# A change to a kernel

A Trainium2 kernel in Tile. Each change is traced through the code before it is run; then its result is given, and at the end why.

## The inputs

From the reference program:

~~~python
D_MODEL = 1024
BATCH = 1
SEQ = 2048
DEPTH = 1
D_PLE = 256
GRID_W = 64
D_NA = D_MODEL // 2
NA_HEADS = 8
NA_HEAD_DIM = D_NA // NA_HEADS
NA_WIN_H = 8
NA_WIN_W = 16
NA_QBLOCK_W = 16
NA_KBLOCK_W = 32
NA_BIAS_H = 2 * NA_WIN_H - 1
NA_BIAS_W = 2 * NA_WIN_W - 1
D_ML = D_MODEL - D_NA
ML_HEADS = 4
ML_HEAD_DIM = D_ML // ML_HEADS
ML_CONV = 5
ML_CHUNK = 128
N_GATES = 4 * ML_HEADS
D_IN = 3 * D_NA + 4 * D_ML + N_GATES
D_MIX = D_NA + D_ML
N_GROUPS = 4
EXPERTS_PER_GROUP = 8
N_EXPERTS = N_GROUPS * EXPERTS_PER_GROUP
TOP_K = 2
D_EXPERT = 512
MOE_BLOCK = 128
EPS = 1e-6
NEG_INF = -1e30
kernel_name = 'hybrid_na2d_mlstm_hmoe_encoder'
_drawn_inputs = setup_inputs
def setup_inputs(seed: int = 0) -> dict:
    key = jax.random.key(seed)
    ks = jax.random.split(key, 26)
    f32 = jnp.float32
    def nrm(k, shape, scale):
        return jax.random.normal(k, shape, f32) * scale
    def gain(k, shape):
        return 1.0 + nrm(k, shape, 0.02)
    f_bias = jnp.linspace(3.0, 6.0, ML_HEADS, dtype=f32)
    b_gate = jnp.concatenate([
        nrm(ks[2], (DEPTH, ML_HEADS), 0.1),
        f_bias + nrm(ks[3], (DEPTH, ML_HEADS), 0.1),
        nrm(ks[4], (DEPTH, ML_HEADS), 0.1),
        f_bias + nrm(ks[5], (DEPTH, ML_HEADS), 0.1)], axis=-1)
    return {
        'x': nrm(ks[0], (BATCH, SEQ, D_MODEL), 1.0),
        'p': nrm(ks[1], (DEPTH, BATCH, SEQ, D_PLE), 1.0),
        'w_in': nrm(ks[6], (DEPTH, D_MODEL, D_IN), D_MODEL ** -0.5),
        'b_gate': b_gate,
        'conv_w': nrm(ks[7], (DEPTH, ML_CONV, 2 * D_ML), ML_CONV ** -0.5),
        'conv_b': nrm(ks[8], (DEPTH, 2 * D_ML), 0.02),
        'rpb': nrm(ks[9], (DEPTH, NA_HEADS, NA_BIAS_H, NA_BIAS_W), 0.1),
        'g_na': gain(ks[10], (DEPTH, D_NA)),
        'g_ml': gain(ks[11], (DEPTH, D_ML)),
        'w_out': nrm(ks[12], (DEPTH, D_MIX, D_MODEL), D_MIX ** -0.5),
        'g_mix': gain(ks[13], (DEPTH, D_MODEL)),
        'g_moe': gain(ks[14], (DEPTH, D_MODEL)),
        'w_route_group': nrm(ks[15], (DEPTH, D_MODEL, N_GROUPS), D_MODEL ** -0.5),
        'b_route_group': nrm(ks[16], (DEPTH, N_GROUPS), 0.01),
        'w_route_expert': nrm(ks[17], (DEPTH, D_MODEL, N_EXPERTS), D_MODEL ** -0.5),
        'b_route_expert': nrm(ks[18], (DEPTH, N_EXPERTS), 0.01),
        'w_exp_gate': nrm(ks[19], (DEPTH, N_EXPERTS, D_MODEL, D_EXPERT), D_MODEL ** -0.5),
        'w_exp_up': nrm(ks[20], (DEPTH, N_EXPERTS, D_MODEL, D_EXPERT), D_MODEL ** -0.5),
        'w_exp_down': nrm(ks[21], (DEPTH, N_EXPERTS, D_EXPERT, D_MODEL), D_EXPERT ** -0.5),
        'g_ple': gain(ks[22], (DEPTH, D_MODEL)),
        'w_ple': nrm(ks[23], (DEPTH, D_PLE, D_MODEL), D_PLE ** -0.5),
        'w_ple_gate': nrm(ks[24], (DEPTH, D_MODEL, D_MODEL), D_MODEL ** -0.5),
        'g_final': gain(ks[25], (D_MODEL,)),
    }
def setup_inputs(seed=0):
    import zlib
    import numpy as np
    out = dict(_drawn_inputs(seed))
    spreads = {}
    factors = {'conv_b': 5.146,
     'g_na': 8.677,
     'g_ml': 16.028,
     'b_route_group': 29.642,
     'b_route_expert': 15.853,
     'g_ple': 64.0,
     'g_final': 7.855,
     'g_moe': 4.965}
    for name, (base, spread) in spreads.items():
        noise = np.random.default_rng([zlib.crc32(name.encode()), seed]).standard_normal(out[name].shape)
        drawn = base * np.exp(spread * noise) if base else spread * noise
        out[name] = jnp.asarray(drawn.astype(out[name].dtype))
    for name, factor in factors.items():
        out[name] = (out[name] * factor).astype(out[name].dtype)
    return out
~~~

## The kernel

This version passes the check below. Parts that the changes do not touch are left out, as marked.

~~~python
import math
from contextlib import ExitStack
import concourse.bass as bass
import concourse.tile as tile
from concourse import mybir
from concourse._compat import with_exitstack
F32 = mybir.dt.float32
R32 = mybir.dt.float32r
BF16 = mybir.dt.bfloat16
I32 = mybir.dt.int32
AF = mybir.ActivationFunctionType
OP = mybir.AluOpType
AX = mybir.AxisListType
PSUM = bass.MemoryType.PSUM
DRAM = bass.MemoryType.DRAM
S = 2048
D = 1024
EPS = 1e-6
NEG = -1e30
CONV = 5
def bcast_rows(ap, n, parts=128, off=0):
    return bass.AP(tensor=ap.tensor, offset=ap.offset + off, ap=[[0, parts], [1, n]])
# ... lines 23 to 29 left out
):
# ... lines 31 to 34 left out
    dpool = ctx.enter_context(tc.tile_pool(name="scratch", bufs=1, space=DRAM))
    cpool = ctx.enter_context(tc.tile_pool(name="consts", bufs=1))
    q_s = dpool.tile([8, 128, S], F32, name="q_s")
    kh_s = dpool.tile([8, 64, S], F32, name="kh_s")
    kl_s = dpool.tile([8, 64, S], F32, name="kl_s")
    v_s = dpool.tile([S, 512], F32, name="v_s")
    qk_s = dpool.tile([1024, S], F32, name="qk_s")
    vm_s = dpool.tile([S, 512], F32, name="vm_s")
    so_s = dpool.tile([S, 512], F32, name="so_s")
    N2, N3 = 10, 3
    NB = 32 + N2 + N3
    NOV = 26
    NT = NB + NOV
    y_s = dpool.tile([2 * S + NT * 128, D], F32, name="y_s")
    ji = cpool.tile([128, 128], I32, name="ji")
    nc.gpsimd.iota(ji, pattern=[[1, 128]], base=0, channel_multiplier=-1)
    ident = cpool.tile([128, 128], F32, name="ident")
    nc.vector.tensor_scalar(ident, ji, 0.0, None, op0=OP.is_equal)
    bg = cpool.tile([128, 16], F32, name="bg")
    nc.sync.dma_start(bg, bcast_rows(b_gate, 16))
    g_i = cpool.tile([128, 2, 4, 16], F32, name="g_i")
    g_f = cpool.tile([128, 2, 4, 16], F32, name="g_f")
    def tok(c):
        return slice(c * 128, c * 128 + 128)
    def rsqrt(pool, ss, n, w):
        v = pool.tile([128, w], F32, name="rs_v")
        nc.vector.tensor_scalar(v, ss, -0.5 / n, -0.5 * EPS, op0=OP.mult, op1=OP.add)
        ri = pool.tile([128, w], I32, name="rs_i")
        nc.vector.tensor_scalar(ri, v.bitcast(I32), 0x7fffffff, 1, op0=OP.bitwise_and, op1=OP.logical_shift_right)
        nc.vector.tensor_scalar(ri, ri, -1, 0x5f3759df - (1 << 22), op0=OP.mult, op1=OP.add)
        r = pool.tile([128, w], F32, name="rs_r")
        t = pool.tile([128, w], F32, name="rs_t")
# ... lines 67 to 76 left out
    def rms_scale(pool, src, n, sq):
        ss = pool.tile([128, 1], F32, name="ss")
        nc.scalar.activation(sq, src, AF.Square, accum_out=ss)
        return rsqrt(pool, ss, n, 1)
    def split(hi, lo, src, sc=1.0):
        nc.scalar.activation(hi, src, AF.Copy, scale=sc)
        if isinstance(sc, float) and sc == 1.0:
            nc.vector.tensor_tensor(lo, src, hi.bitcast(F32), op=OP.subtract)
        else:
            nc.vector.scalar_tensor_tensor(lo, src, sc, hi.bitcast(F32), op0=OP.mult, op1=OP.subtract)
    def sb(stack, name, bufs, side=None):
        return stack.enter_context(tc.tile_pool(name=name, bufs=bufs, side=side, reuse_waits="tile"))
    def psb(stack, name, bufs, side=None):
        return stack.enter_context(tc.tile_pool(name=name, bufs=bufs, space=PSUM, side=side, reuse_waits="tile"))
    RW = 1088
    rp_s = dpool.tile([8, 128, RW], F32, name="rp_s")
    yn_s = dpool.tile([S, 512], F32, name="yn_s")
    nm_s = dpool.tile([128, 128], F32, name="nm_s")
    wi_s = dpool.tile([128, 128], F32, name="wi_s")
    kn_s = dpool.tile([S, 512], F32, name="kn_s")
    cb_s = dpool.tile([16, 128, 516], F32, name="cb_s")
    h_s = dpool.tile([S, D], F32, name="h_s")
    t_s = dpool.tile([S, D], F32, name="t_s")
    ple_s = dpool.tile([S, D], F32, name="ple_s")
    KC0 = (0, 8, 24, 32)
    CT = (0, 1, 1, 2)
    RB = ((0, 0, 12, 0), (8, 4, 16, -4), (16, 12, 16, -4), (24, 20, 12, -4))
    u_c = cpool.tile([128, 8, 16], F32, name="u_c")
    ws_c = cpool.tile([128, 8, 16], F32, name="ws_c")
    gd_c = cpool.tile([128, 8, 16], F32, name="gd_c")
    dcb = cpool.tile([128, 8, 16], F32, name="dcb")
    logit = cpool.tile([128, 16, 36], F32, name="logit")
    rev = cpool.tile([128, 128], F32, name="rev")
    ones = cpool.tile([128, 128], F32, name="ones")
    def gate_prep(gp, gps):
        j2 = gp.tile([128, 128], I32, name="j2", tag="g_b")
# ... lines 113 to 115 left out
        def T(nm, tag=None):
            return gp.tile([128, 128], F32, name=nm, tag=tag or nm)
        def P(shape):
            return gps.tile(shape, F32, name="gps", tag="mm")
        def local(src, nm):
            ps = P([128, 128])
            v = src.rearrange("p d h c -> p (d h c)")
            nc.tensor.matmul(ps[0:64], v[:, 0:64], ident, start=True, stop=True)
            nc.tensor.matmul(ps[64:128], v[:, 64:128], rev, start=True, stop=True)
            t = T(nm)
            nc.vector.tensor_copy(t, ps)
            return t
# ... lines 128 to 150 left out
        cm = gp.tile([128, 1], F32, name="g_cm")
# ... lines 152 to 158 left out
        row = gp.tile([1, 2, 8, 16], F32, name="g_row")
        nc.vector.tensor_copy(row.rearrange("p a b c -> p a (b c)"), pr)
        mrow = gp.tile([1, 8, 17], F32, name="g_mr")
# ... lines 162 to 164 left out
        mp_ = gp.tile([1, 8, 16], F32, name="g_mp")
# ... lines 166 to 170 left out
        mc = gp.tile([128, 1], F32, name="g_mc")
        nc.vector.tensor_copy(mc, pc)
        M = T("g_M", "g_e")
# ... lines 174 to 190 left out
        def turned(src):
            ps = P([128, 128])
            nc.tensor.transpose(ps, src, ident)
            t = gp.tile([128, 128], F32, name="g_t", bufs=2)
            nc.vector.tensor_copy(t, ps)
            return t
# ... lines 197 to 211 left out
    def na_phase(wk, psc):
        v_r = v_s.rearrange("(r c) d -> r c d", c=64)
        qhs, kls = [], []
        for i in range(2):
            qhs.append(wk.tile([128, 512], R32, name=f"qh{i}", bufs=1))
            kls.append(wk.tile([128, 1280], R32, name=f"kl{i}", bufs=1))
            nc.gpsimd.dma_start(qhs[i][64:128, :], na_hot[i])
        gna = wk.tile([128, 512], F32, name="gna", bufs=1)
# ... lines 220 to 223 left out
        def prep(u):
# ... lines 225 to 229 left out
            if h % 4 == 0 and j == 0:
                vL = []
                for rg in range(5):
                    r_ = K0 + 4 * rg
                    vL.append([])
                    for cb in range(4):
                        t = wk.tile([128, 256], F32, name="vL", tag="vL", bufs=22)
# ... lines 237 to 240 left out
            if h % 4 == 0:
                cur["o"] = dict(cur["o"])
                cur["o"][j] = wk.tile([128, 4, 256], F32, name="o_all", bufs=3)
            if j == 0:
                kd = wk.tile([128, 1280], R32, name="kd")
# ... lines 246 to 251 left out
                bt = wk.tile([128, 528], F32, name="bt")
# ... lines 253 to 256 left out
            qt = wk.tile([128, 512], R32, name="qt")
# ... lines 258 to 260 left out
            mn = wk.tile([128, 4], F32, name="mn", bufs=3)
            sm = wk.tile([128, 4], F32, name="sm", bufs=3)
            return cur["k"] + (cur["v"], cur["o"][j], qt, qh, mn, sm)
        def score(u, cb, t):
# ... lines 265 to 271 left out
            sc = psc.tile([128, 512], F32, name="sc")
# ... lines 273 to 276 left out
            pt = wk.tile([128, 512], F32, name="pt", tag="pt", bufs=3)
# ... lines 278 to 283 left out
        def turn_p(u, cb, pt):
            pr, hg, h, j = units[u]
            nch = RB[pr * 2 + j][2] // 4
            tp = psc.tile([128, 4, 128], F32, name="tp")
            for c in range(nch):
                nc.tensor.transpose(tp[:, c, :], pt[:, c * 128:(c + 1) * 128], ident)
            pT = wk.tile([128, 4, 128], F32, name="pT")
            if cb % 2:
                nc.vector.tensor_copy(pT[:, :nch, :], tp[:, :nch, :])
            else:
                nc.scalar.activation(pT[:, :nch, :], tp[:, :nch, :], AF.Copy)
            return pT
        def weigh_v(u, cb, pT, t, po):
# ... lines 297 to 305 left out
            if cb == 3:
                rs = wk.tile([128, 4, 1], F32, name="rs")
# ... lines 308 to 311 left out
        def steps():
            T = {0: prep(0)}
            P, Q, O = {}, {}, {}
            n = len(units) * 4
            for i in range(n + 2):
# ... lines 317 to 325 left out
                if 2 <= i:
                    u, cb = divmod(i - 2, 4)
                    if cb == 0:
                        O[u] = psc.tile([128, 4, 64], F32, name="po", bufs=1)
# ... lines 330 to 332 left out
        def finish(o_all, r0, hg):
            ss = wk.tile([128, 4, 4], F32, name="ss_o")
            for cp in range(2):
                sq = wk.tile([128, 8, 64], F32, name="sq_o", tag="pt", bufs=3)
# ... lines 337 to 346 left out
            for cb in range(4):
                nc.gpsimd.dma_start(yv[r0:r0 + 8, cb * 16:cb * 16 + 16, hg * 256:hg * 256 + 256], o_all[:, cb, :])
        yv = yn_s.rearrange("(r c) d -> r c d", c=64)
        return steps()
    FILL = 8 * 512
    def drain(g):
        for _ in g:
            pass
    def pull(g, n=1):
        for _ in range(n):
            if next(g, self_) is self_:
                return False
        return True
# ... lines 360 to 362 left out
    with ExitStack() as ph:
        apool = sb(ph, "a_act", 2)
        epool = sb(ph, "a_ev", 2)
        pmm = psb(ph, "a_mm", 3)
        gml = epool.tile([128, 512], F32, name="gml", bufs=1)
        cw = epool.tile([128, CONV, 8], F32, name="cw", bufs=1)
        cb_ = epool.tile([128, 8], F32, name="cb_", bufs=1)
        tail = epool.tile([128, 8, 4], F32, name="tail", bufs=1)
        wpools = []
        def load_w(c0, w, sc=1.0):
            wpool = wpools[-1]
            pieces = []
            for k0 in range(0, 8, 2):
                raw = wpool.tile([128, 2, w], F32, name="w_raw", tag="w_raw", bufs=3)
                nc.sync.dma_start(raw, w_in[k0 * 128:(k0 + 2) * 128, c0:c0 + w].rearrange("(k p) c -> p k c", p=128))
                hi = wpool.tile([128, 2, w], R32, name="w_hi", tag="w_hi")
                lo = wpool.tile([128, 2, w], R32, name="w_lo", tag="w_lo")
                split(hi, lo, raw, sc)
                pieces.append((hi, lo))
            return pieces
        aT = {}
        def norm_block(xpool, ptp, b):
            hi = apool.tile([128, 8, 512], R32, name="a_hi", tag="a_hi")
            lo = apool.tile([128, 8, 512], R32, name="a_lo", tag="a_lo")
            aT[b] = (hi, lo)
            for t in range(4):
                r0 = b * 512 + t * 128
                xt = xpool.tile([128, D], F32, name="xt")
                nc.sync.dma_start(xt, x[r0:r0 + 128, :])
                xn = xpool.tile([128, D], F32, name="xn")
                r = rms_scale(xpool, xt, D, xn)
                nc.vector.scalar_tensor_tensor(xn, xt, r, gm, op0=OP.mult, op1=OP.mult)
                for k0 in (0, 4):
                    tp = ptp.tile([128, 4, 128], F32, name="tp")
                    for k in range(4):
                        nc.tensor.transpose(tp[:, k, :], xn[:, (k0 + k) * 128:(k0 + k + 1) * 128], ident)
                    split(hi[:, k0:k0 + 4, t * 128:(t + 1) * 128], lo[:, k0:k0 + 4, t * 128:(t + 1) * 128], tp)
        def group(ps, pairs):
            n = len(pairs)
            cols, c = 0, ps.shape[1]
            for i, (l_, r_) in enumerate(pairs):
                nc.tensor.matmul(ps, l_, r_, start=(i == 0), stop=(i == n - 1))
                cols += c
                if cols >= FILL and i < n - 1:
                    cols = 0
                    yield
        def col_group(W, ct, b):
            hi, lo = aT[b]
            ps = pmm.tile([128, 512], F32, name="mm")
            sl = slice(ct * 128, ct * 128 + 128)
            pairs = []
            for k in range(8):
                wh, wl = (w_[:, k % 2, sl] for w_ in W[k // 2])
                pairs += [(wh, hi[:, k, :]), (wh, lo[:, k, :]), (wl, hi[:, k, :])]
            yield from group(ps, pairs)
            return ps
        def row_group(W, w, b, t):
            hi, lo = aT[b]
            ps = pmm.tile([128, 512], F32, name="mm")
            sl = slice(t * 128, t * 128 + 128)
            pairs = []
            for k in range(8):
                wh, wl = (w_[:, k % 2, :w] for w_ in W[k // 2])
                pairs += [(hi[:, k, sl], wh), (hi[:, k, sl], wl), (lo[:, k, sl], wh)]
            yield from group(ps[:, :w], pairs)
            return ps
        def do_qk(W, u, b, pool, is_k):
            for ct in range(2):
                h0 = u * 4 + ct * 2
                ps = yield from col_group(W, ct, b)
                eh = pool.tile([128, 512], R32, name="eh")
                el = pool.tile([128, 512], R32, name="el")
                if is_k:
                    split(eh, el, ps)
                else:
                    perm = "p (c i j) -> p i c j"
                    split(eh.rearrange(perm, c=4, i=8), el.rearrange(perm, c=4, i=8),
                          ps.rearrange("p (i c j) -> p i c j", c=4, i=8))
                tk = slice(b * 512, b * 512 + 512)
                for j in range(2):
                    pr = slice(j * 64, j * 64 + 64)
                    dh, dl = (kh_s[h0 + j], kl_s[h0 + j]) if is_k else (q_s[h0 + j, 0:64], q_s[h0 + j, 64:128])
                    nc.scalar.dma_start(dh[:, tk], eh.bitcast(F32)[pr])
                    nc.gpsimd.dma_start(dl[:, tk], el.bitcast(F32)[pr])
                yield
        def do_v(W, u, b):
            for t in range(4):
                ps = yield from row_group(W, 256, b, t)
                ev = epool.tile([128, 512], F32, name="ev")
                nc.scalar.activation(ev[:, :256], ps[:, :256], AF.Copy)
                r0 = b * 512 + t * 128
                nc.scalar.dma_start(v_s[r0:r0 + 128, u * 256:u * 256 + 256], ev[:, :256])
                yield
        def do_vog(W, u, b):
            c0 = u * 260
            for t in range(4):
                ps = yield from row_group(W, 260, b, t)
                ev = epool.tile([128, 512], F32, name="ev")
# ... lines 461 to 479 left out
        held = []
        def natural_k(left=0):
            while len(held) > left:
                h, t0, n, acc = held.pop(0)
                for j0 in (0, 512):
                    m = min(n - j0, 512)
                    if m <= 0:
                        continue
                    full, rest = divmod(m, 128)
                    tp = pmm.tile([128, 4, 128], F32, name="mm")
                    kt = epool.tile([128, 4, 128], F32, name="ev")
                    for j in range(0, m, 128):
                        w = min(128, m - j)
                        nc.tensor.transpose(tp[0:w, j // 128, :], acc[:, j0 + j:j0 + j + w], ident)
                    hs = slice(h * 128, h * 128 + 128)
                    r0 = t0 + j0
                    if full:
                        nc.scalar.activation(kt[:, :full, :], tp[:, :full, :], AF.Copy)
                        nc.scalar.dma_start(kn_s[r0:r0 + full * 128, hs].rearrange("(j p) e -> p j e", p=128),
                                            kt[:, :full, :])
                    if rest:
                        nc.scalar.activation(kt[0:rest, full, :], tp[0:rest, full, :], AF.Copy)
                        nc.scalar.dma_start(kn_s[r0 + full * 128:r0 + m, hs], kt[0:rest, full, :])
        def do_mqk(W, u, b):
            for ct in range(2):
                c = u * 2 + ct
                z = epool.tile([128, 520], F32, name="z")
# ... lines 507 to 520 left out
                acc = epool.tile([128, 520], F32, name="acc")
# ... lines 522 to 532 left out
                if c >= 4:
                    held.append((c - 4, t0, n, acc))
                yield
        with ExitStack() as p0:
            wpools.append(sb(p0, "a_w0", 8))
            xpool = sb(p0, "a_x", 2)
            ptp = psb(p0, "a_tp", 2)
            gm = xpool.tile([128, D], F32, name="gm", bufs=1)
            nc.sync.dma_start(gm, bcast_rows(g_mix, D))
            def unit(kind, u):
                if kind == "q":
                    return load_w(u * 256, 256, 0.125), lambda W, b: do_qk(W, u, b, xpool, False)
                if kind == "k":
                    return load_w(512 + u * 256, 256), lambda W, b: do_qk(W, u, b, xpool, True)
                if kind == "v":
                    return load_w(1024 + u * 256, 256), lambda W, b: do_v(W, u, b)
                if kind == "g":
                    return load_w(2560 + u * 260, 260), lambda W, b: do_vog(W, u, b)
                return load_w(1536 + u * 256, 256), lambda W, b: do_mqk(W, u, b)
            def run(units, blocks):
                us = [unit(*u) for u in units]
                for b in blocks:
                    for W, f in us:
                        drain(f(W, b))
            def late(units, blocks):
                us = [unit(*units[0])]
                for i in range(len(units)):
                    if i + 1 < len(units):
                        us.append(unit(*units[i + 1]))
                    W, f = us[i]
                    for b in blocks:
                        yield from f(W, b)
            norm_block(xpool, ptp, 0)
            Wq = unit("q", 0)
            norm_block(xpool, ptp, 1)
            nc.sync.dma_start(gml, bcast_rows(g_ml, 512))
            for j in range(CONV):
# ... lines 570 to 573 left out
            rt = xpool.tile([8, 26, 32], F32, name="xt")
            nc.vector.memset(rt, 0.0)
            nc.sync.dma_start(rt[:, 5:20, 0:31], rpb[0])
            for i in range(8):
                nc.sync.dma_start(bass.AP(tensor=rp_s.tensor, offset=rp_s.offset + i * (16 * RW + 32),
                                          ap=[[128 * RW, 8], [RW + 1, 16], [1, 832]]),
                                  rt.rearrange("h (o a) b -> h o (a b)", o=1).to_broadcast([8, 16, 832]))
            for b in (0, 1):
                drain(Wq[1](Wq[0], b))
            for u in (("q", 1), ("k", 0), ("k", 1), ("v", 0), ("v", 1), ("g", 0), ("g", 1), ("g", 2), ("g", 3),
                      ("m", 0), ("m", 1)):
                run([u], (0, 1))
            run([("m", 2), ("m", 3)], (0, 1))
            natural_k()
            norm_block(xpool, ptp, 2)
            norm_block(xpool, ptp, 3)
            run([("q", 0), ("q", 1)], (2, 3))
            for u in (("k", 0), ("k", 1), ("v", 0), ("v", 1)):
                run([u], (2, 3))
        gw = sb(ph, "g_w", 1)
        wpools.append(sb(ph, "a_w1", 6))
        nas = na_phase(sb(na, "n_w", 2, "right"), psb(na, "n_sc", 2, "right"))
        with tc.manual_schedule(engines={mybir.EngineType.PE}):
            fill = late([("g", 3), ("g", 0), ("g", 1), ("g", 2)] + [("m", u) for u in (2, 3, 0, 1)], (2, 3))
            gate = gate_prep(gw, pmm)
            n = 0
            while pull(fill):
# ... lines 601 to 603 left out
                n += 1
            drain(gate)
            natural_k()
    if stop <= 2:
        return
    w1 = cpool.tile([128, 16], F32, name="w1")
    w2 = cpool.tile([128, 16], F32, name="w2")
    lcs = ExitStack()
    lc = sb(lcs, "l_c", 1)
    with ExitStack() as ph:
        lw = sb(ph, "l_w", 2)
        pqk = psb(ph, "l_qk", 1)
        pst = psb(ph, "l_st", 2)
        io = lc.tile([128, 128], F32, name="io")
        nc.gpsimd.iota(io, pattern=[[1, 128]], base=0, channel_multiplier=0, allow_small_or_imprecise_dtypes=True)
        oh1 = lc.tile([128, 16, 32], F32, name="oh1")
        oh2 = lc.tile([128, 16, 32], F32, name="oh2")
        mk = []
        for d, op in ((0, OP.is_lt), (1, OP.is_gt)):
            m = lc.tile([128, 1, 128], F32, name=f"mk{d}")
            nc.vector.tensor_scalar(m[:, 0, :], ji, 0.0, NEG, op0=op, op1=OP.mult)
            mk.append(m.to_broadcast([128, 4, 128]))
        gmo = lc.tile([128, D], F32, name="gmo")
        nc.sync.dma_start(gmo, bcast_rows(g_moe, D))
        wr = lc.tile([128, 8, 36], F32, name="wr")
        nc.sync.dma_start(wr[:, :, 0:4], w_route_group[0].rearrange("(k p) g -> p k g", p=128))
        nc.sync.dma_start(wr[:, :, 4:36], w_route_expert[0].rearrange("(k p) g -> p k g", p=128))
        gmc = lc.tile([128, 8], F32, name="gmc")
# ... lines 632 to 634 left out
        def load_vm(c):
            v1 = lw.tile([128, 4, 129], F32, name="v1", bufs=3)
            nc.sync.dma_start(v1[:, :, 0:128], vm_s[tok(c), :].rearrange("p (h e) -> p h e", h=4))
            nc.vector.memset(v1[:, :, 128:129], 1.0)
            return v1
        def weigh(d, cc, v1, act=False):
            vw = lw.tile([128, 4, 129], F32, name="vw")
            if act:
                for h in range(4):
                    nc.scalar.activation(vw[:, h, :], v1[:, h, :], AF.Copy, scale=ws_c[:, d * 4 + h, cc:cc + 1])
                return vw
            wv = ws_c[:, d * 4:d * 4 + 4, cc:cc + 1]
            nc.gpsimd.tensor_tensor(vw, v1, wv.to_broadcast([128, 4, 129]), op=OP.mult)
            return vw
        def new_state(d, cc, C, Cn, kn, vw, hps=(0, 1)):
            for hp in hps:
                st = pst.tile([128, 2, 129], F32, name="st")
                for j in range(2):
                    h = hp * 2 + j
                    nc.tensor.matmul(st[:, j, :], kn[:, h, :], vw[:, h, :], start=True, stop=True)
                for j in range(2):
                    h = hp * 2 + j
                    nc.vector.scalar_tensor_tensor(Cn[:, h, :], C[:, h, :], dcb[:, d * 4 + h, cc:cc + 1], st[:, j, :],
                                                   op0=OP.mult, op1=OP.add)
        def state():
            return lw.tile([128, 4, 129], F32, name="Cn", tag="C", bufs=3)
        def zero_state():
            C = state()
            nc.vector.memset(C, 0.0)
            return C
        def load_kn(c):
            kn = lw.tile([128, 4, 128], F32, name="kn", bufs=3)
            nc.sync.dma_start(kn, kn_s[tok(c), :].rearrange("p (h e) -> p h e", h=4))
            return kn
        def scores(c):
            qT = lw.tile([128, 4, 128], F32, name="qT")
            nc.sync.dma_start(qT, qv[:, 0:4, tok(c)])
            kT = lw.tile([128, 4, 128], F32, name="kT")
            nc.sync.dma_start(kT, qv[:, 4:8, tok(c)])
            qk = pqk.tile([128, 4, 128], F32, name="qk")
# ... lines 675 to 677 left out
            for d in range(2):
                cc = c if d == 0 else 15 - c
                bc = lw.tile([128, 4, 128], F32, name="bc")
                nc.sync.dma_start(bc, bass.AP(tensor=nm_s.tensor, offset=nm_s.offset + (d * 64 + cc) * 128,
                                              ap=[[0, 128], [2048, 4], [1, 128]]))
                qw = lw.tile([128, 4, 128], F32, name="qw", bufs=4)
# ... lines 684 to 687 left out
                E = lw.tile([128, 4, 128], F32, name="E", bufs=4)
# ... lines 689 to 693 left out
        def sides(c):
            v1 = load_vm(c)
            Cb = lw.tile([128, 4, 129], F32, name="Cb")
            nc.sync.dma_start(Cb, cb_s[c].rearrange("p (h e) -> p h e", h=4))
            kn = load_kn(c)
            so = lw.tile([128, 4, 128], F32, name="so")
            nc.sync.dma_start(so, so_s[tok(c), :].rearrange("p (h e) -> p h e", h=4))
            return v1, Cb, kn, so
        with tc.manual_schedule(engines={mybir.EngineType.PE}):
            s0, s1, s2, s3 = {}, {}, {}, {}
            C = zero_state()
            ld = {c: (load_kn(c), load_vm(c)) for c in (15, 14, 13)}
            pull(nas, 6)
            for c in range(15, -1, -1):
# ... lines 708 to 710 left out
                if c:
# ... lines 712 to 718 left out
                    C = Cn
# ... lines 720 to 726 left out
        for k in range(8):
            raw = lw.tile([128, D], F32, name="wo_raw", tag="tT", bufs=1)
            nc.sync.dma_start(raw, w_out[0, k * 128:(k + 1) * 128, :])
            hi = wopool.tile([128, D], R32, name="wo_hi", bufs=8)
            lo = wopool.tile([128, D], R32, name="wo_lo", bufs=8)
# ... lines 732 to 736 left out
        def mix(c, d, hf, Eq, v1, Cd):
            cc = c if d == 0 else 15 - c
            E, qw = Eq
            dn = lw.tile([128, 4], F32, name="dn")
            for hp_ in range(2):
                nd = pnd.tile([128, 2, 129], F32, name="nd", tag="nd")
# ... lines 743 to 759 left out
        def head_norm(hf, so):
            ss = lw.tile([128, 4], F32, name="ss_m")
            sq = lw.tile([128, 128], F32, name="sq_m", bufs=1)
            for h in range(4):
                nc.scalar.activation(sq, hf[:, h, :], AF.Square, accum_out=ss[:, h:h + 1])
            r = rsqrt(lw, ss, 128, 4)
            for h in range(4):
                nc.vector.scalar_tensor_tensor(hf[:, h, :], hf[:, h, :], r[:, h:h + 1], so[:, h, :],
                                               op0=OP.mult, op1=OP.mult)
        def turn(c, hf):
            yn = lw.tile([128, 512], F32, name="yn")
            nc.sync.dma_start(yn, yn_s[tok(c), :])
            yh = lw.tile([128, 8, 128], R32, name="yh")
            yl = lw.tile([128, 8, 128], R32, name="yl")
            for k0 in (0, 4):
                ty = pmm.tile([128, 4, 128], F32, name="mm")
                for j in range(4):
                    src = yn[:, j * 128:j * 128 + 128] if k0 == 0 else hf[:, j, :]
                    nc.tensor.transpose(ty[:, j, :], src, ident)
                split(yh[:, k0:k0 + 4, :], yl[:, k0:k0 + 4, :], ty)
            return yh, yl
        def project(c2, yh, yl, hx):
            ps = pmm.tile([128, 512], F32, name="mm")
            cs = slice(c2 * 512, c2 * 512 + 512)
            m = 0
            for k in range(8):
                for a_, w_ in ((yh, his[k]), (yh, los[k]), (yl, his[k])):
                    nc.tensor.matmul(ps, a_[:, k, :], w_[:, cs], start=(m == 0), stop=(m == 23))
                    m += 1
            nc.vector.tensor_tensor(hx[:, cs], ps, hx[:, cs], op=OP.add)
        def norm_t(c, hx):
            nc.gpsimd.dma_start(h_s[tok(c), :], hx)
            tn = lw.tile([128, D], F32, name="tn")
            r = rms_scale(lw, hx, D, tn)
            nc.vector.scalar_tensor_tensor(tn, hx, r, gmo, op0=OP.mult, op1=OP.mult)
            nc.gpsimd.dma_start(t_s[tok(c), :], tn)
            return hx, r
        def turn_t(hx):
            tT = lw.tile([128, 8, 128], F32, name="tT", bufs=1)
            for k0 in (0, 4):
                tp = pmm.tile([128, 4, 128], F32, name="mm")
                for k in range(4):
                    nc.tensor.transpose(tp[:, k, :], hx[:, (k0 + k) * 128:(k0 + k + 1) * 128], ident)
                nc.scalar.activation(tT[:, k0:k0 + 4, :], tp, AF.Copy)
            return tT
        def route(c, tT, r):
            lg = pmm.tile([128, 36], F32, name="mm")
            for k in range(8):
                nc.tensor.matmul(lg, tT[:, k, :], wr[:, k, :], start=(k == 0), stop=(k == 7))
            nc.vector.tensor_scalar(logit[:, c, :], lg, r, None, op0=OP.mult)
        br = lc.tile([128, 36], F32, name="br")
        nc.sync.dma_start(br[:, 0:4], bcast_rows(b_route_group, 4))
        nc.sync.dma_start(br[:, 4:36], bcast_rows(b_route_expert, 32))
        el = lc.tile([128, 16, 32], F32, name="el")
        el2 = lc.tile([128, 16, 32], F32, name="el2")
        oh = lc.tile([128, 16, 32], BF16, name="oh")
        gl = lc.tile([128, 16, 4], F32, name="gl")
        og = lc.tile([128, 16, 4], F32, name="og")
        sm = [lc.tile([128, 16], F32, name=f"sm{j}") for j in range(6)]
        def tt(o, a, b_, op):
            nc.vector.tensor_tensor(o, a, b_, op=op)
        def be(ap, n=32, c=16):
            return ap.rearrange("p (o e) -> p o e", o=1).to_broadcast([128, c, n])
# ... lines 823 to 825 left out
            def b3(ap, n):
                return ap[:, cc].rearrange("p (c o) -> p c o", o=1).to_broadcast([128, nb, n])
            def red(o, src, op):
                nc.vector.tensor_reduce(o[:, cc], src[:, cc], axis=AX.X, op=op)
            def first_max(m, ix, eq, src, n):
                e_ = eq[:, cc]
                red(m, src, OP.max)
                tt(e_, src[:, cc], b3(m, n), OP.is_lt)
                nc.vector.scalar_tensor_tensor(e_, e_, 1000.0, be(io[:, 0:n], n, nb), op0=OP.mult, op1=OP.add)
                red(ix, eq, OP.min)
                tt(e_, be(io[:, 0:n], n, nb), b3(ix, n), OP.is_equal)
# ... lines 837 to 865 left out
        C = zero_state()
        with tc.manual_schedule(engines={mybir.EngineType.PE}):
            for i in range(1, 20):
                c1, c2, c3, c4 = i - 1, i - 2, i - 3, i - 4
                if 0 <= c1 < 16:
                    Eqs, (v1, Cb, kn, so) = s0.pop(c1)
                    hf = lw.tile([128, 4, 128], F32, name="hf")
# ... lines 873 to 877 left out
                    if c1 < 15:
                        new_state(0, c1, C, Cn, kn, vw, (1,))
                        C = Cn
# ... lines 881 to 885 left out
                if 0 <= c3 < 16:
                    yh, yl = s2.pop(c3)
                    hx = lw.tile([128, D], F32, name="hx")
# ... lines 889 to 905 left out
    idx = cpool.tile([128, NT], I32, name="idx")
    dst = cpool.tile([128, NT], I32, name="dst")
    eid = cpool.tile([1, 32], I32, name="eid")
    oid = cpool.tile([1, NOV], I32, name="oid")
    novr = cpool.tile([1, 1], I32, name="novr")
    with ExitStack() as ph:
# ... lines 912 to 915 left out
        def rt3(nm, n=32):
            return rp.tile([128, 16, n], F32, name=nm)
        vcol = rp.tile([128, 32], F32, name="vcol")
        nc.gpsimd.iota(vcol, pattern=[[128, 32]], base=1, channel_multiplier=1, allow_small_or_imprecise_dtypes=True)
        dump = rp.tile([128, NT], F32, name="dump")
        nc.gpsimd.iota(dump, pattern=[[128, NT]], base=2 * S + 1, channel_multiplier=1,
                       allow_small_or_imprecise_dtypes=True)
        tri = rp.tile([128, 128], BF16, name="tri")
        nc.vector.tensor_scalar(tri, ji, 0.0, -1.0, op0=OP.is_le, op1=OP.mult)
        fresh = rp.tile([128, 32, 16], F32, name="fresh")
        nc.vector.memset(fresh, 1.0)
        nc.vector.memset(fresh[:, :, 0:1], 0.0)
        oneb = rp.tile([128, 128], BF16, name="oneb")
# ... lines 929 to 931 left out
        tb = rps.tile([128, 16, 32], F32, name="tb")
        nc.tensor.matmul(tb.rearrange("p c e -> p (c e)"), oneb, ohv, start=True, stop=True)
        px = rps.tile([128, 16, 32], F32, name="px")
        nc.tensor.matmul(px.rearrange("p c e -> p (c e)"), tri, ohv, start=True, stop=True)
        pre = rp.tile([128, 32, 16], F32, name="pre")
        tbe = rp.tile([128, 32, 16], F32, name="tbe")
# ... lines 938 to 943 left out
        def r1(nm):
            return rp.tile([128, 32], F32, name=nm)
        key = r1("key")
        nc.vector.scalar_tensor_tensor(key, cnt, 32.0, io[:, 0:32], op0=OP.mult, op1=OP.subtract)
        cmpm = rp.tile([128, 32, 32], F32, name="cmpm")
# ... lines 949 to 966 left out
        ovi = rp.tile([128, 32], I32, name="ovi")
# ... lines 968 to 983 left out
        ecol = rp.tile([32, 2], F32, name="ecol")
# ... lines 985 to 987 left out
        def by_rank(col, row, op, hi_, o_):
            pc = rps.tile([32, 32], F32, name="pc")
            nc.tensor.matmul(pc[:, 0:1], row[0:1, :], ones[0:1, 0:1], start=True, stop=True)
            rc = rp.tile([32, 1], F32, name="rc", bufs=2)
            nc.vector.tensor_copy(rc, pc[:, 0:1])
            em = rp.tile([32, 32], F32, name="em", bufs=2)
            nc.vector.tensor_scalar(em, io[0:32, 0:32], rc, None, op0=op)
            pe_ = rps.tile([32, 32], F32, name="pc")
            nc.tensor.matmul(pe_[0:1, :], ecol[:, col:col + 1], em, start=True, stop=True)
            nc.vector.tensor_scalar(o_, pe_[0:1, 0:hi_], 31.0, None, op0=OP.min)
# ... lines 998 to 1000 left out
        pix = rps.tile([128, NT], F32, name="pix")
        n = 0
        iom = io[:, 0:NT]
        for kk, o_ in enumerate((oh1, oh2)):
            tt(o_, o_, sl, OP.mult)
            sf = rp.tile([128, 16], F32, name=f"sf{kk}")
            nc.vector.tensor_reduce(sf, o_, axis=AX.X, op=OP.add)
            bi = rp.tile([128, 16], I32, name=f"bi{kk}")
            nc.vector.tensor_copy(bi, sf)
            nc.vector.tensor_scalar(bi, bi, 7, None, op0=OP.arith_shift_right)
            bf = rp.tile([128, 16], F32, name=f"bf{kk}")
            nc.vector.tensor_copy(bf, bi)
            of = rp.tile([128, 16], F32, name=f"of{kk}")
            nc.vector.scalar_tensor_tensor(of, bf, -128.0, sf, op0=OP.mult, op1=OP.add)
            for c in range(16):
                oo = rp.tile([128, 128], F32, name="oo", bufs=16)
                (nc.gpsimd if c % 3 == 2 else nc.vector).tensor_scalar(oo, io, of[:, c:c + 1], None, op0=OP.is_equal)
                ob = rp.tile([128, NT], F32, name="ob", bufs=16)
# ... lines 1019 to 1022 left out
        ixs = rp.tile([128, NT], F32, name="ixs")
# ... lines 1024 to 1029 left out
        wpr = pp.tile([128, 2, D], F32, name="wpr", bufs=1)
        nc.sync.dma_start(wpr, w_ple[0].rearrange("(k p) c -> p k c", p=128))
        wph = pp.tile([128, 2, D], R32, name="wph", bufs=1)
        wpl = pp.tile([128, 2, D], R32, name="wpl", bufs=1)
        split(wph, wpl, wpr)
        for c in range(12):
            pt = pp.tile([128, 256], F32, name="pt_p")
            nc.sync.dma_start(pt, p[0, 0, tok(c), :])
            tp = pps.tile([128, 2, 128], F32, name="ptp")
            for k in range(2):
                nc.tensor.transpose(tp[:, k, :], pt[:, k * 128:k * 128 + 128], ident)
            th = pp.tile([128, 2, 128], R32, name="pth")
            tl = pp.tile([128, 2, 128], R32, name="ptl")
            split(th, tl, tp)
            po = pp.tile([128, D], F32, name="po_p")
            for c2 in range(2):
                ps = pps.tile([128, 512], F32, name="pmm")
# ... lines 1047 to 1057 left out
    with ExitStack() as ph:
        NPC = 14
        wp = ph.enter_context(tc.tile_pool(name="m_w", reuse_waits="tile", bufs=NPC))
        pgu = ph.enter_context(tc.tile_pool(name="m_gu", reuse_waits="tile", bufs=4, space=PSUM))
        ptr = ph.enter_context(tc.tile_pool(name="m_tr", reuse_waits="tile", bufs=2, space=PSUM))
        py = ph.enter_context(tc.tile_pool(name="m_y", reuse_waits="tile", bufs=2, space=PSUM))
        def wide():
            return wp.tile([128, D], F32, name="yo", tag="yo", bufs=3)
        wide()
        gpl = wp.tile([128, 8], F32, name="gpl", bufs=1)
        nc.sync.dma_start(gpl, g_ple.rearrange("o (k p) -> p (o k)", p=128))
        def piece(src, sc=1.0):
            raw = wp.tile([128, D], F32, name="m_raw", tag="m_raw", bufs=4)
            nc.sync.dma_start(raw.rearrange("p (k c) -> p k c", k=src.shape[1]), src)
            hi = wp.tile([128, D], R32, name="m_hi", tag="m_hi")
            lo = wp.tile([128, D], R32, name="m_lo", tag="m_lo")
            split(hi, lo, raw, sc)
            return hi, lo
        def pieces(w_, ev, k0=0, k1=4):
            rows = w_.shape[2] // 4
            return [piece(w_[0, bass.ds(ev, 1), k * rows:(k + 1) * rows, :]
                          .rearrange("o (k p) f -> p (o k) f", p=128)) for k in range(k0, k1)]
        def turn_in(pool, src, n, nm, bufs, out_):
            hi = pool.tile([128, n, 128], R32, name=nm + "h", bufs=bufs)
            lo = pool.tile([128, n, 128], R32, name=nm + "l", bufs=bufs)
            out_.append((hi, lo))
            for k0 in range(0, n, 4):
                tp = ptr.tile([128, 4, 128], F32, name="tr")
                for k in range(4):
                    nc.tensor.transpose(tp[:, k, :], src[:, (k0 + k) * 128:(k0 + k + 1) * 128], ident)
                split(hi[:, k0:k0 + 4, :], lo[:, k0:k0 + 4, :], tp)
                yield
        def transposed(pool, src, n, nm, bufs):
            out_ = []
            drain(turn_in(pool, src, n, nm, bufs, out_))
            return out_[0]
        def prod(pairs, wts, w, c0, q0=0, q1=8):
            per = D // w
            n = per * len(wts)
            for q, (wh, wl) in list(enumerate(wts))[q0:q1]:
                for ps, hi, lo in pairs:
                    for kk in range(per):
                        k = q * per + kk
                        o = kk * w + c0
                        for i, (a_, w_) in enumerate(((hi, wh), (hi, wl), (lo, wh))):
                            nc.tensor.matmul(ps, a_[:, k, :], w_[:, o:o + 512], start=(k == 0 and i == 0),
                                             stop=(k == n - 1 and i == 2))
        with tc.tile_pool(name="m_x", reuse_waits="tile", bufs=2) as mp:
            scat = []
            def gather(ixs_):
                xgs = []
                for ix in ixs_:
                    xg = mp.tile([128, D], F32, name="xg", bufs=3)
                    nc.gpsimd.indirect_dma_start(out=xg, out_offset=None, in_=t_s,
                                                 in_offset=bass.IndirectOffsetOnAxis(ap=ix, axis=0))
                    xgs.append(xg)
                return xgs
            def turn_x(xgs, out_):
                for xg in xgs:
                    yield from turn_in(mp, xg, 8, "x", 4, out_)
            def banks(xs):
                return [(pgu.tile([128, 512], F32, name="gu"), xh, xl) for xh, xl in xs]
            def silu(gs_):
                hss = []
                for ps, _, _ in gs_:
                    hs = mp.tile([128, 512], F32, name="hs", bufs=3)
                    nc.scalar.activation(hs, ps, AF.Silu)
                    hss.append(hs)
                return hss
            def gated(hss, us):
                for hs, (ps, _, _) in zip(hss, us):
                    nc.vector.tensor_tensor(hs, ps, hs, op=OP.mult)
            def turn_h(hs):
                return transposed(mp, hs, 4, "h", 2)
            def down(h_, weights, ds_, side=None, again=False):
                hh, hl = h_
                yo = wide()
                for c2 in range(2):
                    if side:
                        pull(side)
                    ps_y = py.tile([128, 512], F32, name="py")
# ... lines 1139 to 1152 left out
            def slots(r):
                b0 = r + min(r, N2) + min(r, N3)
                return [b0 + j for j in range(1 + (r < N2) + (r < N3))]
            def fetch(r):
                return gather([idx[:, bk:bk + 1] for bk in slots(r)])
# ... lines 1158 to 1161 left out
            with tc.For_i(0, nov) as j:
                oe = mp.tile([1, 1], I32, name="oe")
                nc.vector.tensor_copy(oe, oid[0:1, bass.ds(j, 1)])
                ov_ = nc.sync.value_load(oe[0:1, 0:1], min_val=0, max_val=31)
                ox = mp.tile([128, 1], I32, name="ox")
                nc.vector.tensor_copy(ox, idx[:, bass.ds(j + NB, 1)])
                od = mp.tile([128, 1], I32, name="od")
# ... lines 1169 to 1178 left out
            def ple_tile(t):
                yo = wide()
                xh, xl = xs[0]
                for c2 in range(2):
                    ps = pgu.tile([128, 512], F32, name="gu")
                    prod([(ps, xh[:, 2 * t:2 * t + 2, :], xl[:, 2 * t:2 * t + 2, :])], wpe, 1024, c2 * 512)
                    nc.scalar.activation(yo[:, c2 * 512:c2 * 512 + 512], ps, AF.Copy)
                nc.scalar.dma_start(ple_s[tok(12 + t), :], yo)
            with tc.manual_schedule(engines={mybir.EngineType.PE}):
# ... lines 1188 to 1190 left out
                for n, r in enumerate(order + [None]):
                    if r is not None:
# ... lines 1193 to 1199 left out
                        else:
                            pg = mp.tile([128, D], F32, name="xg", bufs=3)
# ... lines 1202 to 1242 left out
        ep = ph.enter_context(tc.tile_pool(name="e_x", reuse_waits="tile", bufs=2))
        es = sb(ph, "e_s", 4)
        gfi = ep.tile([128, D], F32, name="gfi", bufs=1)
# ... lines 1246 to 1248 left out
        def ple_in(c):
            h = ep.tile([128, D], F32, name="h2", bufs=4)
            nc.sync.dma_start(h, h_s[tok(c), :])
            for r0, w_ in ((0, w1), (S, w2)):
                yg = ep.tile([128, D], F32, name="yg", bufs=3)
                nc.sync.dma_start(yg, y_s[r0 + c * 128:r0 + c * 128 + 128, :])
                nc.vector.scalar_tensor_tensor(h, yg, w_[:, c:c + 1], h, op0=OP.mult, op1=OP.add)
            return h, rms_scale(es, h, D, yg)
        def ple_half(nn, r, n_, c2):
            ps = pgu.tile([128, 512], F32, name="gu")
            prod([(ps,) + nn], wg, 1024, c2 * 512)
            nc.scalar.activation(n_[:, c2 * 512:c2 * 512 + 512], ps, AF.Sigmoid, scale=r)
        def ple_out(c, h, n_):
            pl = ep.tile([128, D], F32, name="pl")
            nc.sync.dma_start(pl, ple_s[tok(c), :])
            nc.vector.tensor_tensor(n_, n_, pl, op=OP.mult)
            nc.gpsimd.tensor_tensor(h, h, n_, op=OP.add)
            r = rms_scale(es, h, D, n_)
            if c < 14:
                nc.scalar.activation(n_, h, AF.Copy, scale=r)
                nc.gpsimd.tensor_tensor(n_, n_, gfi, op=OP.mult)
            else:
                nc.vector.scalar_tensor_tensor(n_, h, r, gfi, op0=OP.mult, op1=OP.mult)
            nc.gpsimd.dma_start(out[tok(c), :], n_)
# ... lines 1273 to 1287 left out
_INS = ['x', 'p', 'w_in', 'b_gate', 'conv_w', 'conv_b', 'rpb', 'g_na', 'g_ml', 'w_out', 'g_mix', 'g_moe',
# ... lines 1289 to 1309 left out
def host_arrays(inputs):
    import numpy as np
    arrays = {n: np.ascontiguousarray(inputs[n]) for n in _INS}
    arrays['na_hot'], arrays['na_bad'] = _na_consts()
    return arrays
def kernel(**inputs):
# ... lines 1316 to 1319 left out
    for name, a in host_arrays(inputs).items():
        arrays[f"in_{name}_dram"] = a
        args.append(nc.dram_tensor(f"in_{name}_dram", a.shape, mybir.dt.from_np(a.dtype), kind="ExternalInput").ap())
    args.append(nc.dram_tensor("out_0_dram", (1, S, D), F32, kind="ExternalOutput").ap())
# ... lines 1324 to 1328 left out
~~~

## The check

Each version is built for the chip and then run in the instruction-level simulator with its race detector on. The run must end, and the outputs must be finite and agree with the reference within bounds. A version can fail by a data race, a semaphore race, a deadlock, NaN or inf, wrong values, a read of memory that it has not written, or a refusal by the build. The simulator fills memory that was never written with NaN and refuses most reads of bytes that still belong to an earlier tile. Tile gives a tile its slot at its first write; tiles of one tag take their slots in the order in which the code first writes them, while other ready work may be reordered; a deadlock over slots is found when the kernel is built.

## Change 1, to the kernel above

~~~diff
--- before.py
+++ after.py
@@ -381,22 +381,26 @@
                 pieces.append((hi, lo))
             return pieces
         aT = {}
+        def norm_tile(xpool, ptp, b, t):
+            if t == 0:
+                aT[b] = tuple(apool.tile([128, 8, 512], R32, name=n_, tag=n_) for n_ in ("a_hi", "a_lo"))
+            hi, lo = aT[b]
+            r0 = b * 512 + t * 128
+            xt = xpool.tile([128, D], F32, name="xt", bufs=3)
+            nc.sync.dma_start(xt, x[r0:r0 + 128, :])
+            xn = xpool.tile([128, D], F32, name="xn")
+            if r0 == 0:
+                nc.sync.dma_start(gm, bcast_rows(g_mix, D))
+            r = rms_scale(xpool, xt, D, xn)
+            nc.vector.scalar_tensor_tensor(xn, xt, r, gm, op0=OP.mult, op1=OP.mult)
+            for k0 in (0, 4):
+                tp = ptp.tile([128, 4, 128], F32, name="tp")
+                for k in range(4):
+                    nc.tensor.transpose(tp[:, k, :], xn[:, (k0 + k) * 128:(k0 + k + 1) * 128], ident)
+                split(hi[:, k0:k0 + 4, t * 128:(t + 1) * 128], lo[:, k0:k0 + 4, t * 128:(t + 1) * 128], tp)
         def norm_block(xpool, ptp, b):
-            hi = apool.tile([128, 8, 512], R32, name="a_hi", tag="a_hi")
-            lo = apool.tile([128, 8, 512], R32, name="a_lo", tag="a_lo")
-            aT[b] = (hi, lo)
             for t in range(4):
-                r0 = b * 512 + t * 128
-                xt = xpool.tile([128, D], F32, name="xt")
-                nc.sync.dma_start(xt, x[r0:r0 + 128, :])
-                xn = xpool.tile([128, D], F32, name="xn")
-                r = rms_scale(xpool, xt, D, xn)
-                nc.vector.scalar_tensor_tensor(xn, xt, r, gm, op0=OP.mult, op1=OP.mult)
-                for k0 in (0, 4):
-                    tp = ptp.tile([128, 4, 128], F32, name="tp")
-                    for k in range(4):
-                        nc.tensor.transpose(tp[:, k, :], xn[:, (k0 + k) * 128:(k0 + k + 1) * 128], ident)
-                    split(hi[:, k0:k0 + 4, t * 128:(t + 1) * 128], lo[:, k0:k0 + 4, t * 128:(t + 1) * 128], tp)
+                norm_tile(xpool, ptp, b, t)
         def group(ps, pairs):
             n = len(pairs)
             cols, c = 0, ps.shape[1]
@@ -445,8 +449,8 @@
                     nc.scalar.dma_start(dh[:, tk], eh.bitcast(F32)[pr])
                     nc.gpsimd.dma_start(dl[:, tk], el.bitcast(F32)[pr])
                 yield
-        def do_v(W, u, b):
-            for t in range(4):
+        def do_v(W, u, b, ts=range(4)):
+            for t in ts:
                 ps = yield from row_group(W, 256, b, t)
                 ev = epool.tile([128, 512], F32, name="ev")
                 nc.scalar.activation(ev[:, :256], ps[:, :256], AF.Copy)
@@ -538,7 +542,6 @@
             xpool = sb(p0, "a_x", 2)
             ptp = psb(p0, "a_tp", 2)
             gm = xpool.tile([128, D], F32, name="gm", bufs=1)
-            nc.sync.dma_start(gm, bcast_rows(g_mix, D))
             def unit(kind, u):
                 if kind == "q":
                     return load_w(u * 256, 256, 0.125), lambda W, b: do_qk(W, u, b, xpool, False)
@@ -562,28 +565,35 @@
                     W, f = us[i]
                     for b in blocks:
                         yield from f(W, b)
-            norm_block(xpool, ptp, 0)
+            norm_tile(xpool, ptp, 0, 0)
+            Wv = [unit("v", 0)[0], unit("v", 1)[0]]
+            for t in range(4):
+                if t:
+                    norm_tile(xpool, ptp, 0, t)
+                for u in range(2):
+                    drain(do_v(Wv[u], u, 0, (t,)))
             Wq = unit("q", 0)
             norm_block(xpool, ptp, 1)
+            drain(Wq[1](Wq[0], 0))
+            for u in range(2):
+                drain(do_v(Wv[u], u, 1))
+            drain(Wq[1](Wq[0], 1))
             nc.sync.dma_start(gml, bcast_rows(g_ml, 512))
             for j in range(CONV):
                 nc.sync.dma_start(cw[:, j, :], conv_w[0, j].rearrange("(c p) -> p c", p=128))
             nc.sync.dma_start(cb_, conv_b[0].rearrange("(c p) -> p c", p=128))
             for t_ in (gml, cw, cb_):
                 nc.vector.tensor_scalar(t_, t_, 0.5, None, op0=OP.mult)
-            rt = xpool.tile([8, 26, 32], F32, name="xt")
+            rt = xpool.tile([8, 26, 32], F32, name="xt", bufs=3)
             nc.vector.memset(rt, 0.0)
             nc.sync.dma_start(rt[:, 5:20, 0:31], rpb[0])
             for i in range(8):
                 nc.sync.dma_start(bass.AP(tensor=rp_s.tensor, offset=rp_s.offset + i * (16 * RW + 32),
                                           ap=[[128 * RW, 8], [RW + 1, 16], [1, 832]]),
                                   rt.rearrange("h (o a) b -> h o (a b)", o=1).to_broadcast([8, 16, 832]))
-            for b in (0, 1):
-                drain(Wq[1](Wq[0], b))
-            for u in (("q", 1), ("k", 0), ("k", 1), ("v", 0), ("v", 1), ("g", 0), ("g", 1), ("g", 2), ("g", 3),
-                      ("m", 0), ("m", 1)):
+            for u in (("q", 1), ("k", 0), ("k", 1), ("m", 0), ("m", 1), ("m", 2), ("m", 3), ("g", 0), ("g", 1)):
                 run([u], (0, 1))
-            run([("m", 2), ("m", 3)], (0, 1))
+            run([("g", 2), ("g", 3)], (0, 1))
             natural_k()
             norm_block(xpool, ptp, 2)
             norm_block(xpool, ptp, 3)
~~~

### Trace

1. The hunks, in order.
 - Hunk 1: `norm_block` becomes a loop over `norm_tile`. `a_hi`/`a_lo` are made at `t == 0`, tag `xt` goes from 2 to 3 slots, and the `gm` load moves inside, under `r0 == 0`.
 - Hunk 2: `do_v` takes a list `ts` of row tiles.
 - Hunk 3: the early `gm` DMA is removed.
 - Hunk 4, the start: one norm tile, two v weight sets `Wv`, v for block 0 tile by tile, then `Wq = unit("q", 0)`, `norm_block` 1, q on block 0, v on block 1, q on block 1.
 - Hunk 4, `rt`: it takes `bufs=3` in tag `xt`.
 - Hunk 4, the unit loop: v units are gone, m units come before g, and `("g", 2), ("g", 3)` run as the pair before `natural_k()`.

2. `gm`. Its tile is still made before `unit`. The first read is `scalar_tensor_tensor(xn, xt, r, gm, ...)` in `norm_tile(xpool, ptp, 0, 0)`, and `nc.sync.dma_start(gm, ...)` stands before it in the same call, since r0 = 0·512 + 0 = 0. At every other tile r0 is at least 128 and no rewrite happens. The bytes are written before all reads.

3. `aT`. At t = 0 of block b, `aT[b]` gets two tiles of 8·512·4 = 16384 bytes per partition each, from tags of 2 slots. Block 0 and block 1 hold slots 0 and 1. Block 2 comes only after all `run(..., (0, 1))`. For block 0, `do_v(Wv[u], u, 0, (t,))` reads columns t·128 to t·128+128, which `norm_tile(..., 0, t)` has just written; columns of later t are not touched. `do_qk` on block 0 reads all 512 columns, after t = 3. No unwritten column is read.

4. Tag `xt`. Both users now say `bufs=3`. `rt` is 26·32·4 = 3328 bytes in a slot of 4096. The growth is 4 KiB per partition in `a_x`. The printed large parts of this phase are `a_act` 64 KiB, weights 3·2080 + 16·2080 = 39520 bytes, and `a_x` about 12 + 8 + 4 + 8 = 32 KiB; with `epool` and the constants no printed size brings that near 208 KiB. Space does not look like the question.

5. Tags `w_hi` and `w_lo`. The pool is `sb(p0, "a_w0", 8)` and neither tile call overrides `bufs`, so each tag has 8 slots. `load_w` runs `for k0 in range(0, 8, 2)`: 4 pieces per unit.
 - `Wv = [unit("v", 0)[0], unit("v", 1)[0]]`: w_hi tiles 1 to 4 for v0, 5 to 8 for v1. All 8 slots are taken.
 - `Wq = unit("q", 0)`: w_hi tiles 9 to 12. Tile 9 needs a slot back.
 Which of tiles 1 to 8 can be released by then? A tile is released after all its accessors. v0's pieces are read by `do_v(Wv[0], 0, 0, (t,))` for t = 0..3, and again by `drain(do_v(Wv[u], u, 1))` with u = 0, traced after Wq. v1's pieces are likewise read again with u = 1. None of the 8 is free before the block 1 v matmuls have run.

6. Does this only delay Wq? The v matmuls for block 1 need `aT[1]`, their weights (already resident), and a PSUM slot. Nothing in `norm_block(xpool, ptp, 1)` needs tag `w_hi`: it uses `xt`, `xn`, `tp`, `a_hi`, `a_lo`. If the scheduler could run v block 1 ahead of q block 0, the slots would come back.

7. The PSUM tag answers it. `col_group` and `row_group` both make `pmm.tile([128, 512], F32, name="mm")`, one tag of 3 slots from `psb(ph, "a_mm", 3)`. Mm tiles by code order:
 - tiles 1 to 8: v block 0, four t by two u.
 - tiles 9 and 10: `drain(Wq[1](Wq[0], 0))`, ct = 0 and 1.
 - tiles 11 to 14: v0 block 1; tiles 15 to 18: v1 block 1.
 - tiles 19 and 20: q block 1.
 Tiles of one tag are first written in the order of the code. Mm tile 9 is first written by a matmul whose left operand is `wh` of `W[0]` for q, that is w_hi tile 9. Mm tile 11, the first of v block 1, may not be first written before mm tile 9.

8. The chain then closes:
 - w_hi tile 9 is first written by `nc.scalar.activation(hi, src, AF.Copy, scale=sc)` in `split`, and waits for the release of a Wv piece.
 - v0's first piece is released after v0's matmuls on block 1, mm tiles 11 to 14.
 - mm tile 11 comes after mm tile 9 in tag `mm`.
 - mm tile 9 needs w_hi tile 9.
 Would a piece of v1 serve instead? Its last readers are mm tiles 15 to 18, later still. Three free mm slots do not help: what holds tile 11 is the order of first writes, not the number of slots. Tag `ev` orders nothing that breaks the cycle.

9. The passing code had the opposite shape. It loaded `Wq` once and used it for blocks 0 and 1 before the next unit, and its pair `run([("m", 2), ("m", 3)], (0, 1))` holds exactly 8 pieces with no third unit loaded in between. `late` loads unit i+1 before using unit i with 6 slots, but there the waiting unit's matmuls come after those of the unit that frees the slots, so that wait is met.

10. Remaining places. `run([("g", 2), ("g", 3)], (0, 1))` holds 8 pieces of 2·260·4 = 2080 bytes, which fits. M units now run singly: blocks 0 then 1 for each unit, so for each c block order is kept for `tail`. `held` may keep entries across the g units. No g line printed makes an `acc`, and `natural_k()` still precedes `norm_block` 2. Most of `do_mqk` is left out, so how many entries remain is not shown. `cw` and `cb_` are loaded before the first m unit, `gml` before the first g unit. `v_s` gets every row of blocks 0 and 1 for both u. The dropped v units in the loop are replaced by the `Wv` calls.

11. Weighing. The cycle of steps 5 to 8 depends on no timing: twelve weight pieces are asked of eight slots while eight have readers still to come, and those readers stand behind the twelfth unit's user in tag `mm`. No other place yields a fault. The forecast is a deadlock over slots, found while the kernel is built, around w_hi tile 9.

Verdict before the run: it deadlocks (chance of passing: 4 in 100).

### Result

The version deadlocked.

~~~text
DeadlockException: Deadlock detected!
Tile w_raw_540 (needed by I-541, InstDMACopy from kernel.py::377) is waiting for a slot of tag 'w_raw' (without tag= or offset=, a tile's tag is its name) of pool 'a_w0' (bufs=3); all of that tag's slots are held by w_raw_522, w_raw_528, w_raw_534.
Tile w_hi_524 (needed by I-526, InstActivation from kernel.py::82) is waiting for a slot of tag 'w_hi' (without tag= or offset=, a tile's tag is its name) of pool 'a_w0' (bufs=8); all of that tag's slots are held by w_hi_153, w_hi_159, w_hi_165, w_hi_171, w_hi_177, w_hi_183, w_hi_189, w_hi_195.
Tile a_hi_3373 (needed by I-3399, InstActivation from kernel.py::82) is waiting for a slot of tag 'a_hi' (without tag= or offset=, a tile's tag is its name) of pool 'a_act' (bufs=2); all of that tag's slots are held by a_hi_115, a_hi_546.
Tile tp_3427 (needed by I-3428, InstMatmult from kernel.py::399) is waiting for a slot of tag 'tp' (without tag= or offset=, a tile's tag is its name) of pool 'a_tp' (bufs=2); all of that tag's slots are held by tp_3394, tp_3401.
Tile xn_3476 (needed by I-3478, InstActivation from kernel.py::79) is waiting for a slot of tag 'xn' (without tag= or offset=, a tile's tag is its name) of pool 'a_x' (bufs=2); all of that tag's slots are held by xn_3410, xn_3443.
Tile xt_3575 (needed by I-3576, InstDMACopy from kernel.py::390) is waiting for a slot of tag 'xt' (without tag= or offset=, a tile's tag is its name) of pool 'a_x' (bufs=3); all of that tag's slots are held by xt_3474, xt_3509, xt_3542.
If the tiles on a line above must be live at the same time, raise bufs= for their tag or give some of them another tag.
  line 1334, in kernel: with tile.TileContext(nc, schedule_with_timeline_sim=True) as tc:
~~~

## Trying a fix

Steps 5 to 8 found it. Tile w_hi_524 is w_hi tile 9, the first piece of Wq, and w_hi_153 to w_hi_195 are the eight Wv pieces in 'a_w0' (bufs=8). A repair must put both v passes over block 1 before the first q group in tag mm.

~~~diff
--- before.py
+++ after.py
@@ -575,8 +575,8 @@
             Wq = unit("q", 0)
             norm_block(xpool, ptp, 1)
-            drain(Wq[1](Wq[0], 0))
             for u in range(2):
                 drain(do_v(Wv[u], u, 1))
-            drain(Wq[1](Wq[0], 1))
+            for b in (0, 1):
+                drain(Wq[1](Wq[0], b))
             nc.sync.dma_start(gml, bcast_rows(g_ml, 512))
             for j in range(CONV):
~~~

V on block 1 now takes mm tiles 9 to 16 and q takes 17 to 20, so no reader of a Wv piece stands behind Wq. Norm block 1 needs no weight slot, and no space is added. The remaining risk is the m units now running before g: the left-out lines of do_mqk decide how many acc tiles stay in held across g, and a second slot fault there could have been hidden. Chance of passing: 88 in 100.

The patched version passed the check.

The run confirms that the patch cures the fault for the check; the patched version was not run on a chip. It keeps all of change 1 except that q on block 0 no longer comes before v on block 1. "A repair must put both v passes over block 1" first is false: v0's pass alone frees four `w_hi` slots, as many as q needs. The `held` risk rested on left-out lines and did not show.

## Why change 1 failed

The rule that decides the case is the stated one, that tiles of one tag are first written in code order. A wait for the weight slot of a piece that the waiting unit's own user needs for its first write in tag `mm` is met only if the readers that free the slot do not stand behind that user in tag `mm`. The message lists no `mm` tile, so that link is traced from the code. Before the change, `Wq` served both blocks before the next unit was loaded.

On a chip. The build stops while the instructions are being ordered, so no program exists and nothing reaches a chip.

The trace in hindsight. The forecast was right. Steps 5 to 8 decided it. The message confirms the eight holders and the waiting piece; the `mm` order is not printed in it, but the patched version changes only that order and passes, which bears it out.

In step 11, "the twelfth unit's user" is a slip: three units are loaded, v0, v1 and q0, and the twelve are pieces; the user is the third unit's.

Step 10 rests on left-out lines of `do_mqk` and `do_vog` for `tail`, `held` and where `gml` is read. Since the patched version passed the same check, the doubts on `gm`, `aT`, `xt`, space and the new unit order are settled as far as that check goes.

To carry over. When a change keeps weight units loaded across a later unit's load, count the new unit's pieces together with those whose last reader is still to come against the tag's slots. If they exceed the slots, check whether the readers that must free them stand behind a user of the new unit, here through the order of first writes in a shared PSUM tag.
